# Two-layer modulated trunk with gated recurrence, attention and gated residual outputs

A Trainium2 kernel in Tile, and a series of changes to it. Each change is traced through the code, then its result is given.

Each projection streams its weights in pieces: a DMA fills `raw`, ScalarE rounds it into `hi`, VectorE forms the remainder `lo`, and TensorE accumulates three products per piece in PSUM. After every piece of a `group`, `step()` runs the deferred calls at the head of `due` and advances the generator at the head of `queue` (recurrence heads or attention), and `pump()` advances `background` (modulation columns and residual gates) at a fractional rate. The start phases interleave layer-0 modulation with the first six projections. Large activations sit in `tpool`, whose tags `tA` to `tM` have one slot each and are passed from one use to the next. Tile inserts the semaphores, so what the code must get right is that no tile's last use waits, directly or through other tiles, for the first write of the tile that takes its slot.

## The inputs

The reference program's inputs, by name, type and shape:

~~~text
x_prompt: float32 [1, 128, 2048]
x_sample: float32 [1, 256, 2048]
state_l0_hgrn: float32 [1, 2, 8, 128, 128]
cache_l0_k: float32 [1, 128, 2, 128]
cache_l0_v: float32 [1, 128, 2, 128]
cache_l1_k: float32 [1, 128, 4, 128]
cache_l1_v: float32 [1, 128, 4, 128]
c: float32 [1, 2048]
c_ctx: float32 [2048]
lb_gamma: float32 [3, 2, 1024]
l0_norm: float32 [2048]
l0_w_mod: float32 [2048, 6144]
l0_b_mod: float32 [6144]
l0_w_in: float32 [2048, 7680]
l0_w_out: float32 [2048, 2048]
l0_a_onorm: float32 [128]
l0_b_qnorm: float32 [128]
l0_b_knorm: float32 [128]
l1_norm: float32 [2048]
l1_w_mod: float32 [2048, 6144]
l1_b_mod: float32 [6144]
l1_w_in: float32 [2048, 5120]
l1_w_out: float32 [2048, 2048]
l1_c_qnorm: float32 [128]
l1_c_knorm: float32 [128]
l1_c_sink: float32 [16]
~~~

## The kernel

This version passes the check below.

~~~python
from contextlib import ExitStack
import concourse.bass as bass
import concourse.tile as tile
from concourse import mybir
from concourse._compat import with_exitstack
F32 = mybir.dt.float32
F32R = mybir.dt.float32r
U8 = mybir.dt.uint8
AF = mybir.ActivationFunctionType
ALU = mybir.AluOpType
AX = mybir.AxisListType
P = 128
D = 2048
KT = D // P
T = 384
EPS = 1e-6
NEG = -1e30
BOOST = 100000
LATER = 0
RATE = 0.9
RATE0 = 0.8
RAWB = 5
LAG = 0
PB = 2
RATE1 = 0.7
RATE2 = 0.4
ON_PE = ()
START = ((0, 1), (1, 2), (2, 4), (4, 8), (8, 12), (12, 16))
C_ID, C_ONE, C_SCAN, C_SEL, C_ALL = 0, 128, 256, 640, 646
C_COS, C_SIN, C_ALL2 = 0, 256, 512
@with_exitstack
def trunk_kernel(ctx: ExitStack, tc: tile.TileContext, I, O):
    nc = tc.nc
    PSUM = bass.MemoryType.PSUM
    cpool = ctx.enter_context(tc.tile_pool(name="cpool", bufs=1))
    wpool = ctx.enter_context(tc.tile_pool(name="wpool", bufs=1))
    hpool = ctx.enter_context(tc.tile_pool(name="hpool", bufs=1))
    tpool = ctx.enter_context(tc.tile_pool(name="tpool", bufs=1))
    mpool = ctx.enter_context(tc.tile_pool(name="mpool", bufs=1))
    psm = ctx.enter_context(tc.tile_pool(name="psm", bufs=4, space=PSUM))
    psx = ctx.enter_context(tc.tile_pool(name="psx", bufs=4, space=PSUM))
    uid = [0]
    def nm(s):
        uid[0] += 1
        return f"{s}_{uid[0]}"
    def px():
        return psx.tile([P, 512], F32, tag="px", name=nm("px"))
    def t6(tag, dt=F32):
        return tpool.tile([P, 1536], dt, tag=f"t{tag}", name=nm(f"t{tag}"))
    def small(n, tag="sm", bufs=3):
        return mpool.tile([P, n], F32, tag=f"{tag}{n}", name=nm(tag), bufs=bufs)
    queue, due = [], []
    def later(n, f):
        while len(due) <= n:
            due.append([])
        due[n].append(f)
    def step():
        if due:
            for f in due.pop(0):
                f()
        while queue:
            try:
                next(queue[0])
                return
            except StopIteration:
                queue.pop(0)
    def drain():
        while queue or due:
            step()
    ct = cpool.tile([P, C_ALL], F32, name="ct")
    nc.sync.dma_start(ct, I["consts"])
    mk = cpool.tile([P, 4 * P], U8, name="mk")
    mkf = t6("K")[:, 0:4 * P]
    nc.scalar.dma_start(mkf, I["masks"])
    nc.vector.tensor_copy(mk, mkf)
    ident = ct[:, C_ID:C_ID + P]
    ones = ct[:, C_ONE:C_ONE + P]
    one1 = ct[:, C_ONE:C_ONE + 1]
    scanm = ct[:, C_SCAN:C_SCAN + T]
    sel, sel4 = ct[:, C_SEL:C_SEL + 2], ct[:, C_SEL + 2:C_SEL + 6]
    m_ge, m_le, m_gt, m_lt = (mk[:, i * P:(i + 1) * P] for i in range(4))
    nhalf = cpool.tile([P, 48], F32, name="nhalf")
    nc.vector.memset(nhalf, -0.5)
    def load_x(tag, g, eng):
        t = t6(tag).rearrange("p (b c) -> p b c", b=3)
        cs = slice(g * 512, (g + 1) * 512)
        eng.dma_start(t[:, 0, :], I["x_prompt"][0, :, cs])
        eng.dma_start(t[:, 1:3, :], I["x_sample"][0, :, cs].rearrange("(b p) c -> p b c", p=P))
        return t
    xs = [load_x("ABCD"[g], g, nc.sync) for g in range(4)]
    rowa = mpool.tile([P, P], F32, tag="p512", bufs=2, name="rowa")
    rowb = mpool.tile([P, P], F32, tag="p512", bufs=2, name="rowb")
    nc.scalar.dma_start(rowb[0:16, :], I["c_ctx"].rearrange("(k p) -> k p", p=P))
    nc.scalar.dma_start(rowb[16:32, :], I["c"][0].rearrange("(k p) -> k p", p=P))
    nc.scalar.dma_start(rowb[32:80, :], I["lb_gamma"].rearrange("i d (h p) -> (i d h) p", p=P))
    for l in range(2):
        nc.scalar.dma_start(rowa[64 * l:64 * l + 16, :], I[f"l{l}_norm"].rearrange("(k p) -> k p", p=P))
        nc.scalar.dma_start(rowa[64 * l + 16:64 * l + 64, :], I[f"l{l}_b_mod"].rearrange("(k p) -> k p", p=P))
    pt = px()
    nc.tensor.transpose(pt[:, 0:80], rowb[0:80, :], ident[0:80, 0:80])
    nc.tensor.transpose(pt[:, 128:256], rowa, ident)
    par = cpool.tile([P, 256], F32, name="par")
    nc.vector.tensor_copy(par[:, 0:80], pt[:, 0:80])
    nc.vector.tensor_copy(par[:, 128:256], pt[:, 128:256])
    gcol = [par[:, 128 + 64 * l:128 + 64 * l + 16] for l in range(2)]
    bcol = [par[:, 128 + 64 * l + 16:128 + 64 * l + 64] for l in range(2)]
    cs32 = cpool.tile([P, KT * 32], F32, name="cs32").rearrange("p (k c) -> p k c", k=KT)
    nc.vector.memset(cs32, 0.0)
    th = small(32)
    nc.scalar.activation(th, par[:, 0:32], AF.Tanh, scale=0.5)
    nc.vector.scalar_tensor_tensor(out=th, in0=th, scalar=1.0, in1=par[:, 0:32], op0=ALU.add, op1=ALU.mult)
    csil = cpool.tile([P, KT, 2], F32, name="csil")
    thv = th.rearrange("p (c k) -> p k c", c=2)
    nc.vector.tensor_scalar(out=csil, in0=thv, scalar1=0.5, scalar2=None, op0=ALU.mult)
    nc.vector.tensor_copy(cs32[:, :, 0:2], csil)
    lbg = par[:, 32:80].rearrange("p (i c) -> p i c", i=3)
    lbm = small(16)
    nc.vector.tensor_tensor(out=lbm, in0=lbg[:, 0], in1=lbg[:, 1], op=ALU.max)
    nc.vector.tensor_tensor(out=lbm, in0=lbm, in1=lbg[:, 2], op=ALU.max)
    lbe = mpool.tile([P, 3, 16], F32, tag="lbe", name="lbe")
    nc.vector.tensor_tensor(out=lbe, in0=lbg, in1=lbm.unsqueeze(1).broadcast_to([P, 3, 16]), op=ALU.subtract)
    nc.scalar.activation(lbe, lbe, AF.Exp)
    lbs = small(16)
    nc.vector.tensor_tensor(out=lbs, in0=lbe[:, 0], in1=lbe[:, 1], op=ALU.add)
    nc.vector.tensor_tensor(out=lbs, in0=lbs, in1=lbe[:, 2], op=ALU.add)
    lb = cpool.tile([P, 16], F32, name="lb")
    nc.vector.reciprocal(lbs, lbs)
    nc.vector.tensor_tensor(out=lb, in0=lbe[:, 0], in1=lbs, op=ALU.mult)
    onh = cpool.tile([P, P], F32, name="onh")
    nc.scalar.dma_start(onh, I["l0_a_onorm"].partition_broadcast(P))
    nc.vector.tensor_scalar(out=onh, in0=onh, scalar1=0.5, scalar2=None, op0=ALU.mult)
    nsink = cpool.tile([P, 16], F32, name="nsink")
    nc.scalar.dma_start(nsink, I["l1_c_sink"].partition_broadcast(P))
    sink = cpool.tile([P, 16], F32, name="sink")
    nc.vector.tensor_copy(sink, nsink)
    nc.vector.tensor_scalar(out=nsink, in0=nsink, scalar1=-1.0, scalar2=None, op0=ALU.mult)
    def swap(out, a, b):
        for i in range(2):
            nc.vector.tensor_tensor(out=out[..., i, :], in0=a[..., 1 - i, :], in1=b[..., i, :], op=ALU.mult)
    def quart(ap):
        return ap.rearrange("p (a two q) -> p a two q", two=2, q=32)
    def rope_tables(w, cosb, sinb):
        wb = apool.tile([P, P], F32, tag=f"wb_{w[-5:]}", name=nm("wb"))
        nc.gpsimd.dma_start(wb, I[w].partition_broadcast(P))
        cw = apool.tile([P, 2, P], F32, tag=f"cw_{w[-5:]}", name=nm("cw"))
        sw = apool.tile([P, 2, P], F32, tag=f"sw_{w[-5:]}", name=nm("sw"))
        for b in range(2):
            nc.vector.tensor_tensor(out=cw[:, b], in0=cosb[:, b], in1=wb, op=ALU.mult)
            swap(quart(sw[:, b]), quart(wb), quart(sinb[:, b]))
        return wb, cw, sw
    modc = [cpool.tile([P, 48, 2], F32, name=f"modc{l}") for l in range(2)]
    acol = [cpool.tile([P, KT, 2], F32, name=f"acol{l}") for l in range(2)]
    def w_view(w, k0, nk, c0, n=512):
        return w[k0 * P:(k0 + nk) * P, c0:c0 + n].rearrange("(k p) c -> p k c", p=P)
    def mod_cols(l, k0, nk, cp):
        like = (lambda a: a.rearrange("p (h b) c -> p h b c", h=2)) if len(cp.shape) == 4 else (lambda a: a)
        nc.vector.tensor_tensor(
            out=like(modc[l][:, k0:k0 + nk, :]), in0=cp,
            in1=like(bcol[l][:, k0:k0 + nk].unsqueeze(2).broadcast_to([P, nk, 2])), op=ALU.add)
        if KT <= k0 < 2 * KT:
            q = slice(k0 - KT, k0 - KT + nk)
            nc.vector.scalar_tensor_tensor(
                out=acol[l][:, q, :], in0=modc[l][:, k0:k0 + nk, :], scalar=1.0,
                in1=gcol[l][:, q].unsqueeze(2).broadcast_to([P, nk, 2]), op0=ALU.add, op1=ALU.mult)
    def mod_pe(l, k0, nk, tag, bufs, lag=False):
        n = nk * P
        k8 = 8 // nk
        ps = px()
        raws = []
        def products(i):
            for j in range(k8):
                kt = k8 * i + j
                nc.tensor.matmul(ps[32 * (j % 4):32 * (j % 4) + 32, 0:n], lhsT=cs32[:, kt, :], rhs=raws[i][:, j],
                                 start=(kt < 4), stop=(kt >= KT - 4))
        for i in range(2 * nk):
            raw = wpool.tile([P, k8, n], F32, tag=tag, bufs=bufs, name=nm("mraw"))
            nc.sync.dma_start(raw, w_view(I[f"l{l}_w_mod"], k8 * i, k8, k0 * P, n))
            raws.append(raw)
            if not lag:
                products(i)
            elif i:
                products(i - 1)
            if i < 2 * nk - 1:
                yield
        if lag:
            yield 0
            products(2 * nk - 1)
        ev = mpool.tile([P, 512], F32, tag="t2", bufs=3, name=nm("ev"))
        nc.scalar.copy(ev[:, 0:n], ps[:, 0:n])
        if lag:
            yield 0
        cp = px()
        for b in range(nk):
            nc.tensor.matmul(cp[:, 2 * b:2 * b + 2], lhsT=ev[:, b * P:b * P + P], rhs=sel, start=True, stop=True)
        mod_cols(l, k0, nk, cp[:, 0:2 * nk].rearrange("p (k c) -> p k c", c=2))
        yield
    def mod_acc(l, grp):
        w = I[f"l{l}_w_mod"]
        acc = mpool.tile([P, 2, 512], F32, tag="acc", name=nm("acc"))
        for k2 in range(8):
            raw = wpool.tile([P, 2, 512], F32, tag="mraw", bufs=2, name=nm("mraw"))
            nc.sync.dma_start(raw, w_view(w, 2 * k2, 2, grp * 512))
            for j in range(2):
                for c in range(2):
                    s = csil[:, 2 * k2 + j, c:c + 1]
                    if k2 == 0 and j == 0:
                        nc.vector.tensor_scalar(out=acc[:, c], in0=raw[:, j], scalar1=s, scalar2=None, op0=ALU.mult)
                    else:
                        nc.vector.scalar_tensor_tensor(out=acc[:, c], in0=raw[:, j], scalar=s, in1=acc[:, c],
                                                       op0=ALU.mult, op1=ALU.add)
            yield 0 if k2 == 7 else None
        return acc
    def mod_dve(l, grp):
        acc = yield from mod_acc(l, grp)
        ps = px()
        for j in range(4):
            nc.tensor.matmul(ps[32 * j:32 * j + 32, 0:256], lhsT=ones[:, 0:32],
                             rhs=acc[:, j % 2, 256 * (j // 2):256 * (j // 2) + 256], start=True, stop=True)
        ev = mpool.tile([P, 512], F32, tag="t2", bufs=3, name=nm("ev"))
        nc.scalar.copy(ev[:, 0:256], ps[:, 0:256])
        yield 0
        cp = px()
        for b in range(2):
            nc.tensor.matmul(cp[:, 4 * b:4 * b + 4], lhsT=ev[:, b * P:b * P + P], rhs=sel4, start=True, stop=True)
        mod_cols(l, 4 * grp, 4, cp[:, 0:8].rearrange("p (b h c) -> p h b c", b=2, h=2))
        yield
    gates = {}
    def mod_gate(l, g, tag):
        acc = yield from mod_acc(l, 8 + g)
        bb = mpool.tile([P, 512], F32, tag="t2", bufs=3, name=nm("bb"))
        c0 = 2 * D + 512 * g
        nc.gpsimd.dma_start(bb, I[f"l{l}_b_mod"][c0:c0 + 512].partition_broadcast(P))
        gb = t6(tag)[:, 0:1024].rearrange("p (c n) -> p c n", c=2)
        for c in range(2):
            ps = px()
            nc.tensor.matmul(ps, lhsT=ones, rhs=acc[:, c], start=True, stop=True)
            nc.vector.tensor_tensor(out=gb[:, c], in0=ps, in1=bb, op=ALU.add)
        gates[l, g] = gb
        yield
    def mod_any(l, grp):
        if grp in ON_PE:
            yield from mod_pe(l, 4 * grp, 2, "mraw", 2, True)
            yield from mod_pe(l, 4 * grp + 2, 2, "mraw", 2, True)
        else:
            yield from mod_dve(l, grp)
    background = []
    pump_state = [0.0, 0.0]
    def unit():
        while background:
            try:
                next(background[0])
                return
            except StopIteration:
                background.pop(0)
    def pump():
        pump_state[0] += pump_state[1]
        while pump_state[0] >= 1.0:
            unit()
            pump_state[0] -= 1.0
    def finish(key):
        while key not in gates and background:
            unit()
    def w_pieces(w, c0, q):
        for k2 in range(2):
            kt = 4 * q + 2 * k2
            with tc.high_priority(BOOST):
                raw = wpool.tile([P, 2, 512], F32, tag="raw", bufs=RAWB, name=nm("raw"))
                nc.sync.dma_start(raw, w_view(w, kt, 2, c0))
                hi = wpool.tile([P, 2, 512], F32R, tag="whi", bufs=2, name=nm("whi"))
                nc.scalar.copy(hi, raw)
                lo = wpool.tile([P, 2, 512], F32R, tag="wlo", bufs=2, name=nm("wlo"))
                nc.vector.tensor_tensor(out=lo, in0=raw, in1=hi.bitcast(F32), op=ALU.subtract)
            yield kt, hi, lo
    def group(w, c0, hq, fm, after=None):
        nt = 4 if fm else 3
        ps = [psm.tile([P, 512], F32, tag="mm", name=nm("mm")) for _ in range(nt)]
        for q in range(4):
            hh, hl = hq[q]
            for kt, hi, lo in w_pieces(w, c0, q):
                for c in range(nt):
                    cs = slice(c * P, c * P + P)
                    for k in range(2):
                        kq = kt + k - 4 * q
                        if fm:
                            ops = ((hi[:, k, cs], hh[:, kq]), (hi[:, k, cs], hl[:, kq]), (lo[:, k, cs], hh[:, kq]))
                        else:
                            ops = ((hh[:, kq, cs], hi[:, k]), (hh[:, kq, cs], lo[:, k]), (hl[:, kq, cs], hi[:, k]))
                        for i, (a, b) in enumerate(ops):
                            nc.tensor.matmul(ps[c][:, 0:T] if fm else ps[c], lhsT=a, rhs=b,
                                             start=(kt + k == 0 and i == 0), stop=(kt + k == KT - 1 and i == 2))
                step()
                pump()
            if after is not None:
                after(q)
        return ps
    def group_a(w, c0, hq, after=None):
        return group(w, c0, hq, True, after)
    def group_b(w, c0, hq, after=None):
        return group(w, c0, hq, False, after)
    def hq_tiles(q):
        return [hpool.tile([P, 4, T], F32R, tag=f"h{s}{q}", name=nm(f"h{s}{q}")) for s in ("h", "l")]
    def sum_sq(ss, x, g):
        for b in range(3):
            junk = mpool.tile([P, 512], F32, tag="t2", bufs=3, name=nm("junk"))
            nc.scalar.activation(junk, x[:, b, :], AF.Square, accum_out=ss[:, b, g:g + 1])
    def turn_x(x, xt, copy):
        for k in range(4):
            ps = px()
            for b in range(3):
                nc.tensor.transpose(ps[:, b * P:b * P + P], x[:, b, k * P:k * P + P], ident)
            copy(xt[:, k, :], ps[:, 0:T])
    def rpow(out, ss, n, eps):
        nc.vector.tensor_scalar(out=out, in0=ss, scalar1=1.0 / n, scalar2=eps, op0=ALU.mult, op1=ALU.add)
        nc.gpsimd.tensor_tensor(out=out, in0=out, in1=nhalf[:, 0:out.shape[1]], op=ALU.pow)
    def rstd_row(ss):
        r = small(3)
        nc.vector.tensor_reduce(out=r, in_=ss, axis=AX.X, op=ALU.add)
        rpow(r, r, D, EPS)
        dg = mpool.tile([P, 3, P], F32, tag="t2", bufs=3, name=nm("dg"))
        for b in range(3):
            nc.vector.tensor_scalar(out=dg[:, b], in0=ident, scalar1=r[:, b:b + 1], scalar2=None, op0=ALU.mult)
        ps = px()
        nc.tensor.matmul(ps[:, 0:T], lhsT=ones, rhs=dg.rearrange("p b t -> p (b t)"), start=True, stop=True)
        rb = mpool.tile([P, T], F32, tag="rb", name=nm("rb"))
        nc.scalar.copy(rb, ps[:, 0:T])
        return rb
    CT = ((0, slice(0, P)), (1, slice(P, T)))
    def modulate(l, q, xt, rb, hq=None, ks=range(4)):
        hh, hl = hq_tiles(q) if hq is None else hq
        for k in ks:
            kt = 4 * q + k
            t = mpool.tile([P, T], F32, tag="ht", bufs=2, name=nm("ht"))
            for c, s in CT:
                a, b = acol[l][:, kt, c:c + 1], modc[l][:, kt, c:c + 1]
                nc.vector.scalar_tensor_tensor(out=t[:, s], in0=xt[:, k, s], scalar=a, in1=rb[:, s],
                                               op0=ALU.mult, op1=ALU.mult)
                nc.scalar.activation(hh[:, k, s], t[:, s], AF.Identity, bias=b)
                nc.vector.scalar_tensor_tensor(out=hl[:, k, s], in0=t[:, s], scalar=b,
                                               in1=hh[:, k, s].bitcast(F32), op0=ALU.add, op1=ALU.subtract)
        return hh, hl
    def split(dst, k, src):
        nc.scalar.copy(dst[0][:, k], src)
        nc.vector.tensor_tensor(out=dst[1][:, k], in0=src, in1=dst[0][:, k].bitcast(F32), op=ALU.subtract)
    RS = 1.0 / P
    def k_prep(l, kv, kh, vv, tabs, pool, ck, cv):
        wb, cw, sw = tabs
        n = kh * P
        ss = small(3 * kh)
        for b in range(3):
            for h in range(kh):
                junk = mpool.tile([P, 512], F32, tag="t2", bufs=3, name=nm("junk"))
                nc.scalar.activation(junk[:, 0:P], kv[:, b, h * P:h * P + P], AF.Square,
                                     accum_out=ss[:, b * kh + h:b * kh + h + 1])
        rpow(ss, ss, P, EPS)
        kc = pool.tile([P, 768], F32, tag="p", bufs=PB, name=nm("ck"))
        nc.gpsimd.dma_start(kc[:, 0:n], ck[0].rearrange("s h d -> s (h d)"))
        for b in range(3):
            k3 = kv[:, b, 0:n].rearrange("p (h d) -> p h d", d=P)
            rb = ss[:, b * kh:(b + 1) * kh].unsqueeze(2).broadcast_to([P, kh, P])
            if b == 0:
                nc.vector.tensor_tensor(out=k3, in0=k3, in1=rb, op=ALU.mult)
                nc.vector.tensor_tensor(out=k3, in0=k3, in1=wb.unsqueeze(1).broadcast_to([P, kh, P]), op=ALU.mult)
            else:
                rope(kv[:, b, 0:n], kh, cw[:, b - 1], sw[:, b - 1])
                nc.vector.tensor_tensor(out=k3, in0=k3, in1=rb, op=ALU.mult)
        nc.gpsimd.dma_start(O[f"k{l}"][0].rearrange("s h d -> s (h d)"), kv[:, 0, 0:n])
        nc.gpsimd.dma_start(O[f"v{l}"][0].rearrange("s h d -> s (h d)"), vv[:, 0, :])
        kT = pool.tile([P, 4, 512], F32, tag="kT", name=nm("kT"))
        for h in range(kh):
            ps = px()
            for i, src in enumerate((kv[:, 1, :], kv[:, 2, :], kc, kv[:, 0, :])):
                nc.tensor.transpose(ps[:, i * P:i * P + P], src[:, h * P:h * P + P], ident)
            nc.scalar.copy(kT[:, h], ps)
        vc = pool.tile([P, 512], F32, tag="cv", name=nm("cv"))
        nc.gpsimd.dma_start(vc[:, 0:n], cv[0].rearrange("s h d -> s (h d)"))
        vs = [vv[:, 1, :], vv[:, 2, :], vc, vv[:, 0, :]]
        return kT, vs
    def rope(x, nh, cw, sw):
        x3 = x.rearrange("p (h d) -> p h d", d=P)
        t2 = mpool.tile([P, 512], F32, tag="t2", bufs=3, name=nm("t2"))
        xv = x.rearrange("p (h a two q) -> p h a two q", h=nh, two=2, q=32)
        tv = t2[:, 0:nh * P].rearrange("p (h a two q) -> p h a two q", h=nh, two=2, q=32)
        sv = sw.rearrange("p (a two q) -> p a two q", two=2, q=32).unsqueeze(1).broadcast_to([P, nh, 2, 2, 32])
        for i in range(2):
            nc.vector.tensor_tensor(out=tv[:, :, :, i, :], in0=xv[:, :, :, 1 - i, :], in1=sv[:, :, :, i, :], op=ALU.mult)
        nc.vector.tensor_tensor(out=x3, in0=x3, in1=cw.unsqueeze(1).broadcast_to([P, nh, P]), op=ALU.mult)
        nc.vector.tensor_tensor(out=x, in0=x, in1=t2[:, 0:nh * P], op=ALU.add)
    def q_prep(qr, tabs, tag):
        wb, cw, sw = tabs
        rs = small(12, "rs", 4)
        for b in range(3):
            for h in range(4):
                junk = mpool.tile([P, 512], F32, tag="t2", bufs=3, name=nm("junk"))
                nc.scalar.activation(junk[:, 0:P], qr[:, b, h * P:h * P + P], AF.Square,
                                     accum_out=rs[:, 4 * b + h:4 * b + h + 1])
        rpow(rs, rs, 1.0, P * EPS)
        nrs = small(12, "nrs", 4)
        nc.vector.tensor_scalar(out=nrs, in0=rs, scalar1=-1.0, scalar2=None, op0=ALU.mult)
        q3 = qr[:, 0, :].rearrange("p (h d) -> p h d", d=P)
        nc.vector.tensor_tensor(out=q3, in0=q3, in1=wb.unsqueeze(1).broadcast_to([P, 4, P]), op=ALU.mult)
        for b in (1, 2):
            rope(qr[:, b, :], 4, cw[:, b - 1], sw[:, b - 1])
        qT = t6(tag).rearrange("p (b c) -> p b c", b=3)
        for b in range(3):
            ps = px()
            for h in range(4):
                nc.tensor.transpose(ps[:, h * P:h * P + P], qr[:, b, h * P:h * P + P], ident)
            nc.scalar.copy(qT[:, b], ps)
        return qT, rs, nrs
    def attend(l, g, units, qT, rs, nrs, kT, vs, oT, pool, pttags):
        def scores(b, hs, ptt):
            n = P if b == 0 else T
            nh = len(hs)
            i = 4 * b + hs[0]
            p = pool.tile([P, 768], F32, tag="p", bufs=PB, name=nm("p"))[:, 0:nh * n].rearrange("p (h k) -> p h k", h=nh)
            mx, nb, sm = (small(nh, t, 4) for t in ("mx", "nb", "sum"))
            ss = []
            if b == 0:
                s = px()
                for j, h in enumerate(hs):
                    nc.tensor.matmul(s[:, j * P:j * P + P], lhsT=qT[:, b, h * P:h * P + P],
                                     rhs=kT[:, g, 3 * P:4 * P], start=True, stop=True)
                    ss.append(s[:, j * P:j * P + P])
                nc.vector.tensor_reduce(out=mx, in_=s.rearrange("p (h k) -> p h k", h=4), axis=AX.X, op=ALU.max)
            else:
                for j, h in enumerate(hs):
                    s = px()
                    nc.tensor.matmul(s[:, 0:n], lhsT=qT[:, b, h * P:h * P + P], rhs=kT[:, g, 0:n], start=True, stop=True)
                    if l == 1:
                        nc.vector.copy_predicated(s[:, P:2 * P] if b == 1 else s[:, 0:P], m_gt if b == 1 else m_lt, neg)
                    nc.vector.tensor_reduce(out=mx[:, j:j + 1], in_=s[:, 0:n], axis=AX.X, op=ALU.max)
                    ss.append(s[:, 0:n])
            nc.vector.tensor_tensor(out=nb, in0=mx, in1=nrs[:, i:i + nh], op=ALU.mult)
            if l == 1:
                sk = slice(4 * g + hs[0], 4 * g + hs[0] + nh)
                nc.vector.tensor_tensor(out=nb, in0=nb, in1=nsink[:, sk], op=ALU.min)
            for j in range(nh):
                nc.scalar.activation(p[:, j], ss[j], AF.Exp, bias=nb[:, j:j + 1], scale=rs[:, i + j:i + j + 1],
                                     accum_out=sm[:, j:j + 1])
            if l == 1:
                nc.vector.tensor_tensor(out=nb, in0=nb, in1=sink[:, sk], op=ALU.add)
                nc.scalar.activation(nb, nb, AF.Exp)
                nc.vector.tensor_tensor(out=sm, in0=sm, in1=nb, op=ALU.add)
            nc.vector.tensor_scalar(out=sm, in0=sm, scalar1=2.0, scalar2=None, op0=ALU.mult)
            nc.vector.reciprocal(sm, sm)
            for j in range(nh):
                nc.scalar.activation(p[:, j], p[:, j], AF.Copy, scale=sm[:, j:j + 1])
            later(LAG, lambda: turn(b, hs, p, ptt))
            if hs[-1] == 3:
                later(LAG + 1, lambda: values(b, ptt))
        def turn(b, hs, p, ptt):
            if b == 0:
                pp = px()
                for j in range(4):
                    nc.tensor.transpose(pp[:, j * P:j * P + P], p[:, j], ident)
                nc.scalar.copy(ptt[:, 0], pp)
                return
            for j, h in enumerate(hs):
                pp = px()
                for k in range(3):
                    nc.tensor.transpose(pp[:, k * P:k * P + P], p[:, j, k * P:k * P + P], ident)
                nc.scalar.copy(ptt[:, :, h * P:h * P + P], pp[:, 0:T].rearrange("p (k c) -> p k c", c=P))
        def values(b, ptt):
            ks = (3,) if b == 0 else (0, 1, 2)
            o = px()
            for j, kb in enumerate(ks):
                nc.tensor.matmul(o, lhsT=vs[kb][:, g * P:g * P + P], rhs=ptt[:, j], start=(j == 0), stop=(j == len(ks) - 1))
            nc.scalar.copy(oT[:, :, b * P:b * P + P], o.rearrange("p (h t) -> p h t", h=4))
        for b in units:
            ptt = t6(pttags[b % 2]).rearrange("p (k c) -> p k c", k=3)
            for hs in ((0, 1, 2, 3),) if b == 0 else ((0, 1), (2, 3)):
                scores(b, hs, ptt)
                yield
    def gate_fm(ps, out):
      with tc.high_priority(BOOST):
        nc.scalar.activation(out, ps, AF.Tanh, scale=0.5)
        nc.vector.scalar_tensor_tensor(out=out, in0=out, scalar=1.0, in1=ps, op0=ALU.add, op1=ALU.mult)
    ss0 = mpool.tile([P, 3, 4], F32, tag="ssx", name="ss0")
    xT = []
    for g in range(4):
        x = xs[g]
        sum_sq(ss0, x, g)
        xt = t6("EFGH"[g]).rearrange("p (k t) -> p k t", k=4)
        turn_x(x, xt, nc.vector.tensor_copy)
        xT.append(xt)
    rb0 = rstd_row(ss0)
    W0 = I["l0_w_in"]
    vt = [None, None]
    def fm_tile(tag):
        return t6(tag).rearrange("p (h t) -> p h t", t=T)
    def tm_tile(tag):
        return t6(tag).rearrange("p (b c) -> p b c", b=3)
    h0 = [hq_tiles(q) for q in range(4)]
    lf = [[fm_tile("AB"[g]) for g in range(2)], [fm_tile("CD"[g]) for g in range(2)]]
    qs = [fm_tile("KL"[g]) for g in range(2)]
    first = [(lf[0][0], 1024), (lf[1][0], 2048), (lf[0][1], 1536), (lf[1][1], 2560), (qs[0], 0), (qs[1], 512)]
    def start_group(acc, c0, k0, k1, copy):
        ps = [psm.tile([P, 512], F32, tag="mm", name=nm("mm")) for _ in range(4)]
        for kt in range(k0, k1, 2):
            n = min(2, k1 - kt)
            raw = wpool.tile([P, n, 512], F32, tag="raw", bufs=RAWB, name=nm("raw"))
            nc.sync.dma_start(raw, w_view(W0, kt, n, c0))
            hi = wpool.tile([P, n, 512], F32R, tag="whi", bufs=2, name=nm("whi"))
            nc.scalar.copy(hi, raw)
            lo = wpool.tile([P, n, 512], F32R, tag="wlo", bufs=2, name=nm("wlo"))
            nc.vector.tensor_tensor(out=lo, in0=raw, in1=hi.bitcast(F32), op=ALU.subtract)
            hh, hl = h0[kt // 4]
            for c in range(4):
                for k in range(n):
                    kq = kt % 4 + k
                    wh, wl = hi[:, k, c * P:c * P + P], lo[:, k, c * P:c * P + P]
                    nc.tensor.matmul(ps[c][:, 0:T], lhsT=wh, rhs=hh[:, kq], start=(kt + k == k0), stop=False)
                    nc.tensor.matmul(ps[c][:, 0:T], lhsT=wh, rhs=hl[:, kq], start=False, stop=False)
                    nc.tensor.matmul(ps[c][:, 0:T], lhsT=wl, rhs=hh[:, kq], start=False, stop=(kt + k == k1 - 1))
            yield
        for c in range(4):
            if copy:
                nc.scalar.copy(acc[:, c], ps[c][:, 0:T])
            else:
                nc.vector.tensor_tensor(out=acc[:, c], in0=acc[:, c], in1=ps[c][:, 0:T], op=ALU.add)
    def start_mod(k0, k1):
        for k in range(k0, k1, 2):
            n = min(2, k1 - k)
            yield from mod_pe(0, k, n, "raw", RAWB)
            yield from mod_pe(0, KT + k, n, "raw", RAWB)
            modulate(0, k // 4, xT[k // 4], rb0, h0[k // 4], range(k % 4, k % 4 + n))
    def start_products(k0, k1):
        for acc, c0 in first:
            yield from start_group(acc, c0, k0, k1, k0 == 0)
    phases = START
    background += [mod_any(1, 4 * p + g) for g in range(4) for p in range(2)]
    pump_state[1] = RATE0
    for _ in start_mod(*phases[0]):
        pass
    for i, (k0, k1) in enumerate(phases):
        nxt, n_nxt = iter(()), 0
        if i + 1 < len(phases):
            k2, k3 = phases[i + 1]
            nxt, n_nxt = start_mod(k2, k3), 4 * (k3 - k2)
        n = len(first) * ((k1 - k0 + 1) // 2)
        done = 0
        for j, _ in enumerate(start_products(k0, k1)):
            while done < (j + 1) * n_nxt // n:
                next(nxt, None)
                done += 1
            pump()
        for _ in nxt:
            pass
    for g in range(2):
        for d in range(2):
            e = lf[d][g]
            nc.vector.tensor_scalar(out=e, in0=e, scalar1=-1.0, scalar2=44.0, op0=ALU.mult, op1=ALU.min)
            nc.scalar.activation(e, e, AF.Exp)
    for g in range(2):
        th = fm_tile("EF"[g])
        nc.scalar.activation(th, qs[g], AF.Tanh, scale=0.5)
        nc.vector.scalar_tensor_tensor(out=qs[g], in0=th, scalar=1.0, in1=qs[g], op0=ALU.add, op1=ALU.mult)
    def evict_tm(ps, t):
        with tc.high_priority(BOOST):
            for b in range(3):
                nc.scalar.copy(t[:, b], ps[b])
    hg_ctx = ctx.enter_context(ExitStack())
    gpool = hg_ctx.enter_context(tc.tile_pool(name="hgpool", bufs=1))
    attz = [gpool.tile([P, 3, P], F32, name=f"attz{d}") for d in range(2)]
    for d in range(2):
        nc.vector.memset(attz[d], 0.0)
    sso = cpool.tile([P, 2, 3, 4], F32, name="sso")
    def log_f(g):
        for d in range(2):
            e = lf[d][g]
            l1 = fm_tile("E")
            for h in range(4):
                hd = d * 8 + 4 * g + h
                nc.scalar.activation(l1[:, h], e[:, h], AF.Ln, bias=one1, scale=lb[:, hd:hd + 1])
            nc.scalar.activation(e, e, AF.Ln, bias=one1)
            nc.vector.tensor_tensor(out=e, in0=l1, in1=e, op=ALU.subtract)
    def hgrn_heads(g):
        log_f(g)
        yield
        for h in range(4):
            hd = 4 * g + h
            s0 = gpool.tile([P, 2, P], F32, tag="s0", bufs=2, name=nm("s0"))
            nc.gpsimd.dma_start(s0, I["state_l0_hgrn"][0, :, hd].rearrange("s k v -> k s v"))
            dirs = []
            for d in range(2):
                dirs.append(hgrn_decay(g, h, d))
                yield
            hold = {}
            later(0, lambda g=g, h=h, dirs=dirs, hold=hold: hgrn_att(g, h, dirs, hold))
            later(1, lambda g=g, h=h, dirs=dirs, hold=hold, s0=s0: hgrn_state(g, h, dirs, hold, s0))
            later(2, lambda g=g, h=h, dirs=dirs, hold=hold, s0=s0: hgrn_out(g, h, dirs, hold, s0))
            yield
    def hgrn_decay(g, h, d):
        fs, sc = (0, 1) if d == 0 else (1, 0)
        hg = gpool.tile([P, 3, T], F32, tag="hg", bufs=2, name=nm("hg"))
        C, Kf, Em = (hg[:, i] for i in range(3))
        x = lf[d][g][:, h]
        if d == 0:
            nc.vector.tensor_tensor_scan(out=C, data0=scanm, data1=x, initial=0.0, op0=ALU.mult, op1=ALU.add)
        else:
            nc.vector.tensor_tensor_scan(out=C[:, ::-1], data0=scanm, data1=x[:, ::-1], initial=0.0,
                                         op0=ALU.mult, op1=ALU.add)
        nc.scalar.activation(Kf, x, AF.Exp)
        nc.scalar.activation(Kf, Kf, AF.Identity, bias=one1, scale=-1.0)
        C6 = C.rearrange("p (s t) -> p s t", t=64)
        ea = C6[:, :, 31:32] if d == 0 else C6[:, :, 32:33]
        nc.vector.tensor_tensor(out=x.rearrange("p (s t) -> p s t", t=64), in0=C6, in1=ea.broadcast_to([P, 6, 64]),
                                op=ALU.subtract)
        dd = small(18, "dd", 4).rearrange("p (s i) -> p s i", i=3)
        nc.scalar.activation(dd[:, :, 0:2], C6[:, :, 31::32] if d == 0 else C6[:, :, 0:33:32], AF.Exp)
        nc.scalar.activation(Em, x, AF.Exp, scale=-1.0)
        nc.scalar.activation(x, x, AF.Exp)
        x6 = x.rearrange("p (s t) -> p s t", t=64)
        nc.vector.tensor_copy(dd[:, :, 2:3], x6[:, :, 63:64] if d == 0 else x6[:, :, 0:1])
        dA, d64, dB = (dd[:, :, i:i + 1] for i in ((0, 1, 2) if d == 0 else (1, 0, 2)))
        Qr, Kr = C, Em
        nc.vector.scalar_tensor_tensor(out=Qr, in0=x, scalar=0.5, in1=qs[g][:, h], op0=ALU.mult, op1=ALU.mult)
        nc.vector.tensor_tensor(out=Kr, in0=Em, in1=Kf, op=ALU.mult)
        v4 = lambda a: a.rearrange("p (b s t) -> p b s t", s=2, t=64)
        b6 = lambda a, i: a.rearrange("p (b s) i -> p b s i", s=2)[:, :, i, :]
        Qx = x[:, 0:192].rearrange("p (b t) -> p b t", t=64)
        Kx = x[:, 192:384].rearrange("p (b t) -> p b t", t=64)
        Q128 = gpool.tile([P, 2, P], F32, tag="q128", bufs=3, name=nm("q128"))
        Q4 = Q128.rearrange("p b (s t) -> p b s t", s=2)
        K4 = Kf[:, 0:2 * P].rearrange("p (b s) -> p b s", b=2)
        K5 = K4.rearrange("p b (s t) -> p b s t", s=2)
        def mulb(out, a, f, n):
            nc.vector.tensor_tensor(out=out, in0=a, in1=f.broadcast_to([P, n, 64]), op=ALU.mult)
        kb = slice(0, 2) if d == 0 else slice(0, 3, 2)
        mulb(Qx, v4(Qr)[:, :, sc], b6(dA, sc), 3)
        mulb(Kx, v4(Kr)[:, :, fs], b6(dB, fs), 3)
        mulb(K5[:, :, sc], v4(Kr)[:, kb, sc], b6(dB, sc)[:, kb], 2)
        mulb(K5[:, :, fs], Kx[:, kb], b6(d64, sc)[:, kb], 2)
        mulb(Q4[:, :, fs], v4(Qr)[:, 1:3, fs], b6(dA, fs)[:, 1:3], 2)
        mulb(Q4[:, :, sc], Qx[:, 1:3], b6(d64, fs)[:, 1:3], 2)
        dt = small(1, "dt", 6)
        nc.vector.tensor_tensor(out=dt, in0=d64[:, 2 * (1 + d)], in1=d64[:, 2 * (1 + d) + 1], op=ALU.mult)
        return Qr, Kr, Qx, Kx, K4, Q128, dt
    def hgrn_att(g, h, dirs, hold):
        kt_ps = px()
        for d in range(2):
            fs, sc = (0, 1) if d == 0 else (1, 0)
            Qr, Kr, Qx, Kx, K4, Q128, dt = dirs[d]
            m1 = px()
            for b in range(3):
                bs = slice(b * P, b * P + P)
                nc.tensor.matmul(m1[:, bs], lhsT=Kr[:, bs], rhs=Qr[:, bs], start=True, stop=True)
            for b in range(3):
                o0 = b * P + 64 * sc
                nc.tensor.matmul(m1[64 * fs:64 * fs + 64, o0:o0 + 64], lhsT=Kx[:, b], rhs=Qx[:, b], start=True, stop=True)
            nc.vector.copy_predicated(attz[d], (m_ge, m_le)[d].unsqueeze(1).broadcast_to([P, 3, P]),
                                      m1[:, 0:T].rearrange("p (b t) -> p b t", b=3))
            for i in range(2):
                nc.tensor.transpose(kt_ps[:, (2 * d + i) * P:(2 * d + i) * P + P], K4[:, i], ident)
        hold["att"] = att = gpool.tile([P, 3, P], F32, tag="att", name=nm("att"))
        nc.vector.tensor_tensor(out=att, in0=attz[0], in1=attz[1], op=ALU.add)
        hold["k4t"] = k4t = gpool.tile([P, 4, P], F32, tag="k4t", name=nm("k4t"))
        nc.scalar.copy(k4t.rearrange("p i s -> p (i s)"), kt_ps)
    def hgrn_state(g, h, dirs, hold, s0):
        hc = slice(h * P, h * P + P)
        u = px()
        for i, b in enumerate((0, 1, 0, 2)):
            nc.tensor.matmul(u[:, i * P:i * P + P], lhsT=hold["k4t"][:, i], rhs=vt[g][:, b, hc], start=True, stop=True)
        uv = u.rearrange("p (d i v) -> p d i v", d=2, i=2)
        so = gpool.tile([P, 2, P], F32, tag="so", name=nm("so"))
        nc.scalar.copy(so, uv[:, :, 0])
        nc.gpsimd.dma_start(O["state"][0, :, 4 * g + h].rearrange("s k v -> k s v"), so)
        hold["s1"] = s1 = gpool.tile([P, 2, P], F32, tag="s1", name=nm("s1"))
        for d in range(2):
            nc.vector.scalar_tensor_tensor(out=s1[:, d], in0=s0[:, d], scalar=dirs[d][6], in1=uv[:, d, 1],
                                           op0=ALU.mult, op1=ALU.add)
    def hgrn_out(g, h, dirs, hold, s0):
        hc = slice(h * P, h * P + P)
        att, s1 = hold["att"], hold["s1"]
        o = px()
        for b in range(3):
            bs = slice(b * P, b * P + P)
            nc.tensor.matmul(o[:, bs], lhsT=att[:, b], rhs=vt[g][:, b, hc], start=True, stop=(b == 0))
            if b:
                f = b - 1
                nc.tensor.matmul(o[:, bs], lhsT=dirs[f][5][:, f], rhs=s0[:, f], start=False, stop=False)
                nc.tensor.matmul(o[:, bs], lhsT=dirs[1 - f][5][:, f], rhs=s1[:, 1 - f], start=False, stop=True)
        for b in range(3):
            junk = mpool.tile([P, 512], F32, tag="t2", bufs=3, name=nm("junk"))
            nc.scalar.activation(junk[:, 0:P], o[:, b * P:b * P + P], AF.Square, accum_out=sso[:, g, b, h:h + 1])
        nc.scalar.copy(vt[g][:, :, hc], o[:, 0:T].rearrange("p (b v) -> p b v", b=3))
    background += [mod_gate(0, g, "KL"[g]) for g in range(2)]
    pump_state[1] = RATE
    for g in range(2):
        vt[g] = tm_tile("GH"[g])
        evict_tm(group_b(W0, 3072 + 512 * g, h0), vt[g])
        queue.append(hgrn_heads(g))
    qr = []
    for g in range(2):
        qr.append(tm_tile("FM"[g]))
        evict_tm(group_b(W0, 5120 + 512 * g, h0), qr[g])
    kv0 = tm_tile("E")
    evict_tm(group_b(W0, 6144, h0), kv0)
    drain()
    hg_ctx.close()
    apool = ctx.enter_context(tc.tile_pool(name="apool", bufs=1))
    neg = apool.tile([P, P], F32, name="neg")
    nc.vector.memset(neg, NEG)
    def tables(l, q, k, tag):
        ct2 = t6(tag)[:, 0:512]
        nc.gpsimd.dma_start(ct2, I["consts2"])
        cosb = ct2[:, 0:256].rearrange("p (b d) -> p b d", b=2)
        sinb = ct2[:, 256:512].rearrange("p (b d) -> p b d", b=2)
        return rope_tables(q, cosb, sinb), rope_tables(k, cosb, sinb)
    oA, oB = [vt[0], vt[1]], [fm_tile("AB"[g]) for g in range(2)]
    def attention0():
        tabq, tabk = tables(0, "l0_b_qnorm", "l0_b_knorm", "K")
        yield
        kT, vs = k_prep(0, kv0, 2, kv0[:, :, 256:512], tabk, apool, I["cache_l0_k"], I["cache_l0_v"])
        yield
        for g in range(2):
            qT, rs, nrs = q_prep(qr[g], tabq, "KL"[g])
            yield
            yield from attend(0, g, (0, 1, 2), qT, rs, nrs, kT, vs, oB[g], apool, "CD")
    queue.append(attention0())
    o0 = [None] * 4
    def norm_oA(g):
        r = small(12)
        rpow(r, sso[:, g].rearrange("p b h -> p (b h)"), P, EPS)
        o4 = oA[g].rearrange("p b (h v) -> p (b h) v", h=4)
        nc.vector.tensor_tensor(out=o4, in0=o4, in1=r.unsqueeze(2).broadcast_to([P, 12, P]), op=ALU.mult)
    for g in range(2):
        norm_oA(g)
        ps = group_b(W0, 4096 + 512 * g, h0)
        G = tm_tile("FM"[g])
        for b in range(3):
            gate_fm(ps[b], G[:, b])
        for b in range(3):
            g4 = G[:, b].rearrange("p (h v) -> p h v", h=4)
            nc.vector.tensor_tensor(out=g4, in0=g4, in1=onh.unsqueeze(1).broadcast_to([P, 4, P]), op=ALU.mult)
        nc.vector.tensor_tensor(out=oA[g], in0=oA[g], in1=G, op=ALU.mult)
    def turn_oA(g):
        o0[g] = hq_tiles(g)
        for h in range(4):
            ps = px()
            for b in range(3):
                nc.tensor.transpose(ps[:, b * P:b * P + P], oA[g][:, b, h * P:h * P + P], ident)
            split(o0[g], h, ps[:, 0:T])
    def split_all(dst, src):
        for h in range(4):
            split(dst, h, src[:, h])
    def gate_heads(ps, o):
        gs = []
        for h in range(4):
            G = mpool.tile([P, T], F32, tag="ht", bufs=2, name=nm("gt"))
            gate_fm(ps[h][:, 0:T], G)
            nc.vector.tensor_tensor(out=o[:, h], in0=o[:, h], in1=G, op=ALU.mult)
    def after0(q):
        if q < 2:
            turn_oA(q)
        if q == 2:
            o0[2] = hq_tiles(2)
            split_all(o0[2], oB[0])
    gate_heads(group_a(W0, 6656, h0), oB[0])
    drain()
    gate_heads(group_a(W0, 7168, h0, after0), oB[1])
    o0[3] = hq_tiles(3)
    split_all(o0[3], oB[1])
    y1d = tc.dram_tile([T, D], F32, name="y1d")
    background += [mod_gate(0, g, "KL"[g % 2]) for g in range(2, 4)]
    pump_state[1] = RATE1
    ss1 = mpool.tile([P, 3, 4], F32, tag="ssx", name="ss1")
    yT = [fm_tile("EFGH"[g]) for g in range(4)]
    for g in range(4):
        x = load_x("CD"[g % 2], g, nc.gpsimd)
        ps = group_b(I["l0_w_out"], 512 * g, o0)
        finish((0, g))
        gb = gates[0, g]
        y = tm_tile("AB"[g % 2])
        for b in range(3):
            with tc.high_priority(BOOST):
                nc.vector.tensor_tensor(out=y[:, b], in0=ps[b], in1=gb[:, min(b, 1)], op=ALU.mult)
                nc.vector.tensor_tensor(out=y[:, b], in0=y[:, b], in1=x[:, b], op=ALU.add)
        nc.gpsimd.dma_start(y1d[:, 512 * g:512 * g + 512].rearrange("(b p) c -> p b c", p=P), y)
        sum_sq(ss1, y, g)
        if g < 3:
            later(0, lambda y=y, g=g: turn_x(y, yT[g], nc.scalar.copy))
        else:
            turn_x(y, yT[g], nc.vector.tensor_copy)
    rb1 = rstd_row(ss1)
    h1 = [modulate(1, q, yT[q], rb1) for q in range(4)]
    W1 = I["l1_w_in"]
    background += [mod_gate(1, g, "ABCK"[g]) for g in range(4)]
    pump_state[1] = RATE2
    tabq, tabk = tables(1, "l1_c_qnorm", "l1_c_knorm", "K")
    k1 = tm_tile("A")
    evict_tm(group_b(W1, 2048, h1), k1)
    v1 = tm_tile("M")
    evict_tm(group_b(W1, 2560, h1), v1)
    oC = [fm_tile("EFGH"[g]) for g in range(4)]
    kv1 = {}
    def prep1():
        kv1["k"], kv1["v"] = k_prep(1, k1, 4, v1, tabk, apool, I["cache_l1_k"], I["cache_l1_v"])
        yield
    def attention1(g, qr):
        qT, rs, nrs = q_prep(qr, tabq, "D")
        yield
        yield from attend(1, g, (0, 1, 2), qT, rs, nrs, kv1["k"], kv1["v"], oC[g], apool, "KL")
    queue.append(prep1())
    for g in range(4):
        qr = tm_tile("BC"[g % 2])
        evict_tm(group_b(W1, 512 * g, h1), qr)
        queue.append(attention1(g, qr))
    o1 = [None] * 4
    def after1(q):
        if q < 3:
            o1[q] = hq_tiles(q)
            split_all(o1[q], oC[q])
    for g in range(4):
        if g == 3:
            drain()
        gate_heads(group_a(W1, 3072 + 512 * g, h1, after1 if g == 3 else None), oC[g])
    o1[3] = hq_tiles(3)
    split_all(o1[3], oC[3])
    for g in range(4):
        y = tm_tile("DL"[g % 2])
        nc.gpsimd.dma_start(y, y1d[:, 512 * g:512 * g + 512].rearrange("(b p) c -> p b c", p=P))
        ps = group_b(I["l1_w_out"], 512 * g, o1)
        finish((1, g))
        gb = gates[1, g]
        for b in range(3):
            t = mpool.tile([P, 512], F32, tag="t2", bufs=3, name=nm("t2"))
            nc.vector.tensor_tensor(out=t, in0=ps[b], in1=gb[:, min(b, 1)], op=ALU.mult)
            nc.vector.tensor_tensor(out=y[:, b], in0=y[:, b], in1=t, op=ALU.add)
            cs = slice(512 * g, 512 * g + 512)
            dst = O["y_prompt"][0, :, cs] if b == 0 else O["y_sample"][0, (b - 1) * P:b * P, cs]
            nc.sync.dma_start(dst, y[:, b])
_INS = ['x_prompt', 'x_sample', 'state_l0_hgrn', 'cache_l0_k', 'cache_l0_v', 'cache_l1_k', 'cache_l1_v', 'c', 'c_ctx',
        'lb_gamma', 'l0_norm', 'l0_w_mod', 'l0_b_mod', 'l0_w_in', 'l0_w_out', 'l0_a_onorm', 'l0_b_qnorm', 'l0_b_knorm',
        'l1_norm', 'l1_w_mod', 'l1_b_mod', 'l1_w_in', 'l1_w_out', 'l1_c_qnorm', 'l1_c_knorm', 'l1_c_sink']
_OUTS = [("y_prompt", (1, 128, 2048)), ("y_sample", (1, 256, 2048)), ("state", (1, 2, 8, 128, 128)),
         ("k0", (1, 128, 2, 128)), ("v0", (1, 128, 2, 128)), ("k1", (1, 128, 4, 128)), ("v1", (1, 128, 4, 128))]
def _constants():
    import numpy as np
    t = np.zeros((P, C_ALL), np.float32)
    t[:, C_ID:C_ID + P] = np.eye(P)
    t[:, C_ONE:C_ONE + P] = 1.0
    t2 = np.zeros((P, C_ALL2), np.float32)
    t[:, C_SCAN:C_SCAN + T] = (np.arange(T) % 64 != 0).astype(np.float32)
    for c in range(2):
        t[c::32, C_SEL + c][:4] = 1.0
    for j in range(4):
        t[32 * j, C_SEL + 2 + j] = 1.0
    inv = (np.float32(10000.0) ** (-np.arange(32, dtype=np.float32) / np.float32(32))).astype(np.float32)
    pos = np.arange(256)
    ar = (pos // 64).astype(np.float32)[:, None] * inv
    ac = (pos % 64).astype(np.float32)[:, None] * inv
    ang = np.concatenate([ar, ar, ac, ac], axis=-1)
    sgn = np.where((np.arange(P) // 32) % 2 == 0, -1.0, 1.0).astype(np.float32)
    t2[:, C_COS:C_COS + 256] = np.cos(ang).reshape(2, P, P).transpose(1, 0, 2).reshape(P, 256)
    t2[:, C_SIN:C_SIN + 256] = (np.sin(ang) * sgn).reshape(2, P, P).transpose(1, 0, 2).reshape(P, 256)
    r, c = np.arange(P)[:, None], np.arange(P)[None, :]
    m = np.concatenate([c >= r, c <= r, c > r, c < r], axis=1).astype(np.float32)
    return t, t2, m
def _program(shapes):
    import concourse.bacc as _bacc
    nc = _bacc.Bacc("TRN2", target_bir_lowering=False, num_devices=1)
    I = {n: nc.dram_tensor(f"in_{n}_dram", s, d, kind="ExternalInput").ap() for n, (s, d) in shapes.items()}
    O = {n: nc.dram_tensor(f"out_{i}_dram", s, F32, kind="ExternalOutput").ap() for i, (n, s) in enumerate(_OUTS)}
    with tile.TileContext(nc) as tc:
        trunk_kernel(tc, I, O)
    return nc
def kernel(**inputs):
    import numpy as _np
    from concourse.bass_utils import run_bass_kernel_spmd as _run
    consts, consts2, masks = _constants()
    arrays = {f"in_{n}_dram": _np.ascontiguousarray(inputs[n]) for n in _INS}
    arrays["in_consts_dram"], arrays["in_consts2_dram"], arrays["in_masks_dram"] = consts, consts2, masks
    shapes = {n[3:-5]: (a.shape, mybir.dt.from_np(a.dtype)) for n, a in arrays.items()}
    r = _run(_program(shapes), [arrays], core_ids=[0])
    return tuple(r.results[0][f"out_{i}_dram"] for i in range(len(_OUTS)))
~~~

## The check

Each version is built for the chip and then run in the instruction-level simulator with its race detector on. The run must end, and the outputs must be finite and agree with the reference within bounds. A version can fail by a data race (a PSUM bank conflict among them), a semaphore race, a deadlock, NaN or inf, wrong values, a read of memory that it has not written, or a refusal by the build. The simulator fills memory that was never written with NaN and refuses most reads of bytes that still belong to an earlier tile. Tile gives a tile its slot at its first write; tiles of one tag take their slots in the order in which the code first writes them, while other ready work may be reordered; a deadlock over slots is found when the kernel is built.

## Change 1, to the kernel above

~~~diff
--- before.py
+++ after.py
@@ -498,7 +498,7 @@
         ps = [psm.tile([P, 512], F32, tag="mm", name=nm("mm")) for _ in range(4)]
         for kt in range(k0, k1, 2):
             n = min(2, k1 - kt)
-            raw = wpool.tile([P, n, 512], F32, tag="raw", bufs=RAWB, name=nm("raw"))
+            raw = wpool.tile([P, n, 512], F32, tag="mraw", bufs=2, name=nm("raw"))
             nc.sync.dma_start(raw, w_view(W0, kt, n, c0))
             hi = wpool.tile([P, n, 512], F32R, tag="whi", bufs=2, name=nm("whi"))
             nc.scalar.copy(hi, raw)
~~~

The change moves the `raw` tile of `start_group` from tag `raw` with `RAWB` slots to tag `mraw` with two slots. Two things are to be checked: whether every `mraw` tile of `start_group` and of the background's `mod_acc` has its last read in code before a later tile needs its slot, and whether `mod_pe` and `w_pieces` remain correctly ordered on tag `raw`.

`start_group` fills `raw` with one DMA, reads it in `nc.scalar.copy(hi, raw)` and in the subtraction into `lo`, issues the piece's matmuls and then reaches `yield`. `pump()` is called after that yield. At `RATE0 = 0.8` the 54 pieces of the six phases ask for 43 units, and with `ON_PE = ()` their only `mraw` user is `mod_acc`: one DMA into `raw`, four vector operations that read it, a yield. Both places request `bufs=2`, and no `mraw` tile has a read outstanding in code when the next is written. The `hi` and `lo` slots also wait only on earlier code, since their matmuls stand before the yield and read `h0` columns that `start_mod` finished before that phase began.

On tag `raw`, `mod_pe(0, ...)` passes `RAWB`, which is 5, and `w_pieces` requests `RAWB` too. There `lag` is False, so `products(i)` follows the DMA of `raws[i]` directly. `w_pieces` first runs after the start phases and reads its tile into `hi` and `lo` before yielding. Every slot is released by code that precedes its next user.

Verdict: it passes the check.

Result: the version passed the check.

## Change 2, to the kernel above

This one passes the check and is taken as given; a later change starts from it.

~~~diff
--- before.py
+++ after.py
@@ -352,7 +352,7 @@
                 nc.scalar.activation(junk[:, 0:P], kv[:, b, h * P:h * P + P], AF.Square,
                                      accum_out=ss[:, b * kh + h:b * kh + h + 1])
         rpow(ss, ss, P, EPS)
-        kc = pool.tile([P, 768], F32, tag="p", bufs=PB, name=nm("ck"))
+        kc = pool.tile([P, 768], F32, tag="p", bufs=2, name=nm("ck"))
         nc.gpsimd.dma_start(kc[:, 0:n], ck[0].rearrange("s h d -> s (h d)"))
         for b in range(3):
             k3 = kv[:, b, 0:n].rearrange("p (h d) -> p h d", d=P)
~~~

## Change 3, on top of change 2

~~~diff
--- before.py
+++ after.py
@@ -264,7 +264,7 @@
         for k2 in range(2):
             kt = 4 * q + 2 * k2
             with tc.high_priority(BOOST):
-                raw = wpool.tile([P, 2, 512], F32, tag="raw", bufs=RAWB, name=nm("raw"))
+                raw = wpool.tile([P, 2, 512], F32, tag="raw", bufs=5, name=nm("raw"))
                 nc.sync.dma_start(raw, w_view(w, kt, 2, c0))
                 hi = wpool.tile([P, 2, 512], F32R, tag="whi", bufs=2, name=nm("whi"))
                 nc.scalar.copy(hi, raw)
@@ -521,15 +521,13 @@
     def start_mod(k0, k1):
         for k in range(k0, k1, 2):
             n = min(2, k1 - k)
-            yield from mod_pe(0, k, n, "raw", RAWB)
-            yield from mod_pe(0, KT + k, n, "raw", RAWB)
+            yield from mod_pe(0, k, n, "raw", 5)
+            yield from mod_pe(0, KT + k, n, "raw", 5)
             modulate(0, k // 4, xT[k // 4], rb0, h0[k // 4], range(k % 4, k % 4 + n))
     def start_products(k0, k1):
         for acc, c0 in first:
             yield from start_group(acc, c0, k0, k1, k0 == 0)
     phases = START
-    background += [mod_any(1, 4 * p + g) for g in range(4) for p in range(2)]
-    pump_state[1] = RATE0
     for _ in start_mod(*phases[0]):
         pass
     for i, (k0, k1) in enumerate(phases):
@@ -543,7 +541,6 @@
             while done < (j + 1) * n_nxt // n:
                 next(nxt, None)
                 done += 1
-            pump()
         for _ in nxt:
             pass
     for g in range(2):
@@ -684,7 +681,7 @@
             junk = mpool.tile([P, 512], F32, tag="t2", bufs=3, name=nm("junk"))
             nc.scalar.activation(junk[:, 0:P], o[:, b * P:b * P + P], AF.Square, accum_out=sso[:, g, b, h:h + 1])
         nc.scalar.copy(vt[g][:, :, hc], o[:, 0:T].rearrange("p (b v) -> p b v", b=3))
-    background += [mod_gate(0, g, "KL"[g]) for g in range(2)]
+    background += [mod_any(1, 4 * p + g) for g in range(4) for p in range(2)] + [mod_gate(0, g, "KL"[g]) for g in range(2)]
     pump_state[1] = RATE
     for g in range(2):
         vt[g] = tm_tile("GH"[g])
~~~

The change moves the layer-1 `mod_any` work from the start phases to the background list ahead of `mod_gate`, and writes three `RAWB` counts as 5. Two things are to be checked: whether all of `modc[1]` and `acol[1]` is written before `modulate(1, ...)` reads it, and whether `gb` takes tags `tK` and `tL` in an order compatible with `attention0`'s tiles.

With `ON_PE = ()` each `mod_any` takes 10 units: eight yields of `mod_acc` and two of `mod_dve`. Eight of them take 80 units and stand before `mod_gate` in `background`. Nine groups of 8 pieces run at `RATE = 0.9`, which is 72 pumps and 64 units. The first `l0_w_out` group adds 6 at `RATE1`. Then `finish((0, g))` with `g = 0` runs `unit()` until `gates` holds that key, which passes through the remaining 10 units and 9 units of `mod_gate`. So all 32 columns that `mod_any` covers in `modc[1]`, and all of `acol[1]`, are written before the later `modulate(1, q, ...)`.

`attention0` starts at piece 41: `ct2` takes `tK` there, the first `qT` takes `tK` at piece 43 and is last read at 48, and the second takes `tL` at 49 and is last read at 54. The first two layer-0 `gb` tiles come after piece 72. The third `mod_gate` reuses `tK` after `y` of `g = 0` has read the first `gb`, and the fourth reuses `tL` after `g = 1`. Each single slot passes to later code.

Verdict: it passes the check.

Result: the version passed the check.

## Change 4, on top of change 3

~~~diff
--- before.py
+++ after.py
@@ -17,14 +17,11 @@
 NEG = -1e30
 BOOST = 100000
 LATER = 0
-RATE = 0.9
-RATE0 = 0.8
-RAWB = 5
-LAG = 0
-PB = 2
+RATE = 1.7
+RATE0 = 0.7
 RATE1 = 0.7
 RATE2 = 0.4
-ON_PE = ()
+ON_PE = (0, 4, 1, 5)
 START = ((0, 1), (1, 2), (2, 4), (4, 8), (8, 12), (12, 16))
 C_ID, C_ONE, C_SCAN, C_SEL, C_ALL = 0, 128, 256, 640, 646
 C_COS, C_SIN, C_ALL2 = 0, 256, 512
@@ -412,7 +409,7 @@
             n = P if b == 0 else T
             nh = len(hs)
             i = 4 * b + hs[0]
-            p = pool.tile([P, 768], F32, tag="p", bufs=PB, name=nm("p"))[:, 0:nh * n].rearrange("p (h k) -> p h k", h=nh)
+            p = pool.tile([P, 768], F32, tag="p", bufs=2, name=nm("p"))[:, 0:nh * n].rearrange("p (h k) -> p h k", h=nh)
             mx, nb, sm = (small(nh, t, 4) for t in ("mx", "nb", "sum"))
             ss = []
             if b == 0:
@@ -445,9 +442,9 @@
             nc.vector.reciprocal(sm, sm)
             for j in range(nh):
                 nc.scalar.activation(p[:, j], p[:, j], AF.Copy, scale=sm[:, j:j + 1])
-            later(LAG, lambda: turn(b, hs, p, ptt))
+            later(0, lambda: turn(b, hs, p, ptt))
             if hs[-1] == 3:
-                later(LAG + 1, lambda: values(b, ptt))
+                later(1, lambda: values(b, ptt))
         def turn(b, hs, p, ptt):
             if b == 0:
                 pp = px()
@@ -498,7 +495,7 @@
         ps = [psm.tile([P, 512], F32, tag="mm", name=nm("mm")) for _ in range(4)]
         for kt in range(k0, k1, 2):
             n = min(2, k1 - kt)
-            raw = wpool.tile([P, n, 512], F32, tag="raw", bufs=RAWB, name=nm("raw"))
+            raw = wpool.tile([P, n, 512], F32, tag="raw", bufs=5, name=nm("raw"))
             nc.sync.dma_start(raw, w_view(W0, kt, n, c0))
             hi = wpool.tile([P, n, 512], F32R, tag="whi", bufs=2, name=nm("whi"))
             nc.scalar.copy(hi, raw)
@@ -528,6 +525,8 @@
         for acc, c0 in first:
             yield from start_group(acc, c0, k0, k1, k0 == 0)
     phases = START
+    background += [mod_any(1, 4 * p + g) for g in range(4) for p in range(2)]
+    pump_state[1] = RATE0
     for _ in start_mod(*phases[0]):
         pass
     for i, (k0, k1) in enumerate(phases):
@@ -541,6 +540,7 @@
             while done < (j + 1) * n_nxt // n:
                 next(nxt, None)
                 done += 1
+            pump()
         for _ in nxt:
             pass
     for g in range(2):
@@ -681,7 +681,7 @@
             junk = mpool.tile([P, 512], F32, tag="t2", bufs=3, name=nm("junk"))
             nc.scalar.activation(junk[:, 0:P], o[:, b * P:b * P + P], AF.Square, accum_out=sso[:, g, b, h:h + 1])
         nc.scalar.copy(vt[g][:, :, hc], o[:, 0:T].rearrange("p (b v) -> p b v", b=3))
-    background += [mod_any(1, 4 * p + g) for g in range(4) for p in range(2)] + [mod_gate(0, g, "KL"[g]) for g in range(2)]
+    background += [mod_gate(0, g, "KL"[g]) for g in range(2)]
     pump_state[1] = RATE
     for g in range(2):
         vt[g] = tm_tile("GH"[g])
~~~

The change returns `mod_any` to the start phases, sends four groups to `mod_pe`, alters `RATE` and `RATE0`, and replaces `RAWB`, `LAG` and `PB` with literals. Two things are to be checked: whether lagged `mod_pe` releases its `mraw` tiles in time with two slots, and whether `gb` and `attention0`'s tiles take tags `tK` and `tL` in an order that lets each slot be released.

In lagged `mod_pe` the DMA of `raws[i]` is issued, then `products(i - 1)`, and only then can `raws[i + 1]` be requested; `products(2 * nk - 1)` comes before `ev`. Two `mraw` tiles are live at most, and the background runs one generator at a time, so two slots suffice.

A lagged `mod_pe` yields 6 times, so a group in `ON_PE` takes 12 units and one in `mod_dve` takes 10: 88 in all. The 54 start pieces at `RATE0 = 0.7` run 37, which leaves 51. The first `mod_gate` writes `gb` on its ninth unit, the 60th. With 0.8 carried over, 35 pumps at 1.7 reach 60.3, inside the 40 pumps of the five `group_b` calls that precede `queue.append(attention0())`.

So `gb` holds the one `tK` slot when `tables` needs it for `nc.gpsimd.dma_start(ct2, I["consts2"])`. The slot is freed once `y` of `l0_w_out` group 0 has read `gb`. That product needs `o0[2]` and `o0[3]`, split from `oB`, which `attention0` fills using the rope tables built from `ct2`. `ct2` waits for `gb`, and `gb` waits for `ct2`.

Verdict: it deadlocks.

Result: the version deadlocked.

~~~text
DeadlockException: Deadlock detected!
Tile tF_1056_5588 (needed by I-5589, InstActivation from kernel.py::473) is waiting for a slot of tag 'tF' of pool 'tpool' (bufs=1); all of that tag's slots are held by tF_675_3671.
Tile whi_1097_5752 (needed by I-5753, InstTensorCopy from kernel.py::267) is waiting for a slot of tag 'whi' of pool 'wpool' (bufs=2); all of that tag's slots are held by whi_1062_5608, whi_1087_5701.
Tile mm_1059_5604 (needed by I-5618, InstMatmult from kernel.py::286) is waiting for a slot of tag 'mm' of pool 'psm' (bufs=4); all of that tag's slots are held by mm_1058_5603, mm_943_5119, mm_944_5120, mm_945_5121.
[cut]
~~~

## Change 5, on top of change 3

~~~diff
--- before.py
+++ after.py
@@ -17,14 +17,10 @@
 NEG = -1e30
 BOOST = 100000
 LATER = 0
-RATE = 0.9
-RATE0 = 0.8
-RAWB = 5
-LAG = 0
-PB = 2
+RATE = 1.7
 RATE1 = 0.7
 RATE2 = 0.4
-ON_PE = ()
+ON_PE = (0, 4, 1, 5)
 START = ((0, 1), (1, 2), (2, 4), (4, 8), (8, 12), (12, 16))
 C_ID, C_ONE, C_SCAN, C_SEL, C_ALL = 0, 128, 256, 640, 646
 C_COS, C_SIN, C_ALL2 = 0, 256, 512
@@ -412,7 +408,7 @@
             n = P if b == 0 else T
             nh = len(hs)
             i = 4 * b + hs[0]
-            p = pool.tile([P, 768], F32, tag="p", bufs=PB, name=nm("p"))[:, 0:nh * n].rearrange("p (h k) -> p h k", h=nh)
+            p = pool.tile([P, 768], F32, tag="p", bufs=2, name=nm("p"))[:, 0:nh * n].rearrange("p (h k) -> p h k", h=nh)
             mx, nb, sm = (small(nh, t, 4) for t in ("mx", "nb", "sum"))
             ss = []
             if b == 0:
@@ -445,9 +441,9 @@
             nc.vector.reciprocal(sm, sm)
             for j in range(nh):
                 nc.scalar.activation(p[:, j], p[:, j], AF.Copy, scale=sm[:, j:j + 1])
-            later(LAG, lambda: turn(b, hs, p, ptt))
+            later(0, lambda: turn(b, hs, p, ptt))
             if hs[-1] == 3:
-                later(LAG + 1, lambda: values(b, ptt))
+                later(1, lambda: values(b, ptt))
         def turn(b, hs, p, ptt):
             if b == 0:
                 pp = px()
@@ -498,7 +494,7 @@
         ps = [psm.tile([P, 512], F32, tag="mm", name=nm("mm")) for _ in range(4)]
         for kt in range(k0, k1, 2):
             n = min(2, k1 - kt)
-            raw = wpool.tile([P, n, 512], F32, tag="raw", bufs=RAWB, name=nm("raw"))
+            raw = wpool.tile([P, n, 512], F32, tag="mraw", bufs=2, name=nm("raw"))
             nc.sync.dma_start(raw, w_view(W0, kt, n, c0))
             hi = wpool.tile([P, n, 512], F32R, tag="whi", bufs=2, name=nm("whi"))
             nc.scalar.copy(hi, raw)
~~~

The change sends four `mod_any` groups to `mod_pe`, raises `RATE` to 1.7, moves `start_group`'s weights to tag `mraw`, and replaces or removes constants. Two things are to be checked: whether `gb` and `attention0`'s tiles take tags `tK` and `tL` in an order that lets each slot be released, and whether `start_group`, `mod_acc` and lagged `mod_pe` can share two `mraw` slots.

The start loop has no `pump()`, so all 88 `mod_any` units (four groups of 12, four of 10) wait for the `group_b` calls. The first `gb` is unit 97 and the second unit 106. At `RATE = 1.7`, 57 pumps run 96 units, so the first `gb` takes `tK` at piece 58; the second takes `tL` at piece 63. `attention0` begins at piece 41, after five groups of 8. `ct2` takes `tK` there, `qT` takes it at 43 and is last read in `scores` at 48. The other `qT` holds `tL` from 49 to 54. The third `mod_gate` needs 9 units, and the 8 pumps of `l0_w_out` group 0 at 0.7 give at most 6, so `y` reads the first `gb` before `tK` is wanted again.

All `start_group` tiles on `mraw` are read into `hi` and `lo` before the background list is filled. Afterwards one generator runs at a time: `mod_acc` reads each `raw` before its yield, and lagged `mod_pe` issues `products(i - 1)` before requesting `raws[i + 1]`, keeping two tiles live for two slots. Across its yields `mod_pe` also holds one of the four `psx` slots in `ps`, and `hgrn_att` keeps at most two more live, `kt_ps` and one `m1`. No remaining line uses the removed constants.

Verdict: it passes the check.

Result: the version passed the check.
